# A change to a kernel

A Trainium2 kernel in raw Bass. Each change is traced through the code before it is run; then its result is given, and at the end why.

## The inputs

From the reference program:

~~~python
D_MODEL = 1024
BATCH = 1
SEQ = 256
DEPTH = 2
GRID_W = 64
CTX_LEN = 256
D_MIX = D_MODEL
HEAD_DIM = 64
CONV_CH = D_MIX // 4
CONV_K = 3
ATT_HEADS = D_MIX // 2 // HEAD_DIM
ATT_KV_HEADS = 2
ATT_GROUP = ATT_HEADS // ATT_KV_HEADS
WINDOW = 128
BLOCK = 128
GLA_HEADS = D_MIX // 4 // HEAD_DIM
GLA_DK = HEAD_DIM
GLA_DV = HEAD_DIM
GLA_RANK = 16
GLA_NORMALIZER = 16.0
GLA_CHUNK = 32
D_FF = ((8 * D_MODEL + 3 * 256 - 1) // (3 * 256)) * 256
N_MOD = 6
ROPE_BASE = 10000.0
EPS = 1e-6
COL_SIZES = (CONV_CH, CONV_CH, CONV_CH,
             ATT_HEADS * HEAD_DIM, ATT_KV_HEADS * HEAD_DIM, ATT_KV_HEADS * HEAD_DIM,
             GLA_HEADS * GLA_DK, GLA_HEADS * GLA_DK, GLA_HEADS * GLA_DV, GLA_HEADS * GLA_DV,
             2 * GLA_RANK)
N_IN = sum(COL_SIZES)
COL_SPLITS = tuple(int(v) for v in np.cumsum(COL_SIZES)[:-1])
N_MEM = 256
MLSTM_HEADS = 4
MLSTM_HEAD_DIM = D_MODEL // 16
MLSTM_WIDTH = MLSTM_HEADS * MLSTM_HEAD_DIM
MLSTM_CHUNK = 64
MLSTM_CONV = 4
def setup_inputs(seed=0):
    out = dict(first_inputs(seed))
    for name, value in second_inputs(seed + 1).items():
        if name != "x":
            out[name + "_2"] = value
    return out
def setup_inputs(seed=0):
    import zlib
    import numpy as np
    out = dict(_drawn_inputs(seed))
    spreads = {}
    factors = {'attn_sink': 3.886,
     'gla_norm_g': 3.989,
     'mlstm_b_i_2': 51.435,
     'conf_ln_b_2': 3.094,
     'norm_xattn_w_2': 3.54,
     'norm_final_w_2': 8.481,
     'mlstm_norm_w_2': 3.621}
    for name, (base, spread) in spreads.items():
        noise = np.random.default_rng([zlib.crc32(name.encode()), seed]).standard_normal(out[name].shape)
        drawn = base * np.exp(spread * noise) if base else spread * noise
        out[name] = __import__('jax').numpy.asarray(drawn.astype(out[name].dtype))
    for name, factor in factors.items():
        out[name] = (out[name] * factor).astype(out[name].dtype)
    return out
~~~

## The kernel

This version passes the check below. Parts that the changes do not touch are left out, as marked.

~~~python
from contextlib import ExitStack
import numpy as np
import concourse.bass as bass
from concourse import mybir
F32 = mybir.dt.float32
F32R = mybir.dt.float32r
U8 = mybir.dt.uint8
ALU = mybir.AluOpType
ACT = mybir.ActivationFunctionType
AX = mybir.AxisListType
P = 128
D = 1024
KT = D // P
T = 256
TT = T // P
EPS = 1e-6
DEPTH = 2
FF = 2816
FT = FF // P
HD = 64
N_EXP = 8
PIECE = 2048
SLOTS = 6
SPLITS = 3
AHEAD = 2
FFN_PIECES = FT + 2 * FT // 4
MOD_PIECES = 6 * D // 256
EARLY = 8
NEG = -1.0e30
# ... lines 30 to 32 left out
def vector_columns():
    at, n = {}, 0
    for layer in range(DEPTH):
        for name, width in B1_COLS.items():
            at[name, layer] = (n, n + width)
            n += width
    for layer in range(DEPTH):
# ... lines 40 to 57 stand in the diff
        def sb(name, shape, dt=F32, over=None):
            n = int(np.prod(shape[1:])) * (1 if dt == U8 else 4)
            at = place[over] if over else place["at"]
            if not over:
                place[name] = at
                place["at"] += -(-n // 32) * 32
            return nc.alloc_sbuf_tensor_at(name, shape, dt, offset=at)
        xT = sb("xT", [P, KT, 2 * T])
# ... lines 66 to 69 left out
        a_hi = sb("a_hi", [P, KT, 2 * T], F32R)
        Z = sb("Z", [P, FT * 2 * T])
        Zr = sb("Zr", [P, FT * 2 * T], F32R, over="Z")
        tok = sb("tok", [P, 4 * 384])
        ring = sb("ring", [P, SLOTS, PIECE])
        ring_lo = sb("ring_lo", [P, SLOTS, PIECE], F32R, over="ring")
        ring_hi = sb("ring_hi", [P, SPLITS, PIECE], F32R)
        cst = sb("cst", [P, N_CONST])
        vec = sb("vec", [P, N_VEC])
        lvl_mask = sb("lvl_mask", [P, 2 * LEVELS, P], U8)
# ... lines 80 to 87 stand in the diff
        psum = ctx.enter_context(nc.psum_tensor("psum", [P, 8, 512], F32))
        bank = [psum[:, i, :] for i in range(8)]
# ... lines 90 to 92 left out
        def const(name, lo=0, hi=None):
            a, b = CONST[name]
            return cst[:, a + lo:(b if hi is None else a + hi)]
        def v(name, layer=0, lo=0, hi=None):
            a, b = VEC[name, layer]
            return vec[:, a + lo:(b if hi is None else a + hi)]
        sems, seen = {}, {}
        def sem(name):
            if name not in sems:
                sems[name] = ctx.enter_context(nc.semaphore(name))
            return sems[name]
        def await_next(e, name, n=1):
            k = seen[e.engine, name] = seen.get((e.engine, name), 0) + n
            e.wait_ge(sem(name), k)
# ... lines 107 to 110 left out
        def link(e, ins):
            name = f"own_{str(e.engine).split('.')[-1]}"
            ins.then_inc(sem(name), 1)
            await_next(e, name)
        def phase_end(e):
            me = {nc.tensor.engine: "pe", nc.scalar.engine: "act", nc.vector.engine: "dve"}[e.engine]
            e.drain().then_inc(sem(f"phase_{me}"), 1)
            for other in ("pe", "act", "dve"):
# ... lines 119 to 145 stand in the diff
                ins.then_inc(sem(last_of), 1)
            elif stream["release"]:
                ins.then_inc(sem("piece_used"), 1)
                stream["release"] = False
            return ins
# ... lines 151 to 154 left out
        def pe_products(pe, groups, ready, who=None, between=lambda g: None):
            counts = {"act": base(pe, "product_out_act"), "dve": base(pe, "product_out_dve")}
            ends = []
            for g, (terms, rows_, n, _, held) in enumerate(groups):
# ... lines 159 to 163 left out
                for k, (stationary, moving) in enumerate(terms):
                    if g == 0:
                        await_next(pe, ready)
                    for i, (w, a) in enumerate(((hi, 0), (hi, 1), (lo, 0))):
                        last = k == len(terms) - 1 and i == 2
                        mm(pe, bank[g % 4][:, 0:n], stationary(w, a), moving(w, a), start=k == 0 and i == 0, stop=last,
                           last_of=f"product_in_{whose(g, who)}" if last else None)
# ... lines 171 to 174 left out
                ends.append((w, counts[w]))
# ... lines 176 to 185 stand in the diff
                await_next(e, f"product_in_{me}")
                for ev in evs:
                    if ev[0] == "copy":
                        _, out, scale, a, b = ev
# ... lines 190 to 220 left out
        def token_major(outs, first=0, lo=0, n=256, held="new"):
# ... lines 222 to 229 left out
        def pe_norm(pe, n0, n1):
            for k in range(KT):
# ... lines 232 to 240 stand in the diff
            act.activation(rs, rs, ACT.Exp, scale=-0.5).then_inc(sem("inverse_rms"), 1)
            for k in range(KT if split else 0):
                await_next(act, "normed")
                for a, b, gain, shift in segments:
                    if shift is not None:
                        ins = act.activation(hT[:, k, a:b], hT[:, k, a:b], ACT.Identity, bias=shift(k))
                if segments[0][3] is not None:
                    link(act, ins)
                act.activation(a_hi[:, k, n0:n1], hT[:, k, n0:n1], ACT.Copy).then_inc(sem("h_rounded"), 1)
        def dve_norm(dve, n0, n1, segments, split=True):
            def rest(k):
                await_next(dve, "h_rounded")
                dve.tensor_tensor(h_lo[:, k, n0:n1], hT[:, k, n0:n1], a_hi[:, k, n0:n1].bitcast(F32),
                                  ALU.subtract).then_inc(sem("h_split"), 1)
# ... lines 255 to 273 left out
                                  ALU.subtract).then_inc(sem("mix_split"), 1)
        THREE = ((0, 0), (0, 1), (1, 0))
        def hid(f, part, of=None):
# ... lines 277 to 323 left out
        def dve_ffn(dve, run, off, gains):
# ... lines 325 to 334 left out
            for j in range(FT // 2):
# ... lines 336 to 339 left out
                for q in range(4 * half, 4 * half + 4):
                    dve.wait_ge(sem("down"), run * 8 + q + 1)
                    ps, x = bank[4 + q % 4][:, 0:T], xT[:, q, off:off + T]
                    dve.scalar_tensor_tensor(x, ps, gains(q), x, ALU.mult, ALU.add).then_inc(sem("down_added"), 1)
# ... lines 344 to 350 stand in the diff
                if i < n:
                    u = units[i]
# ... lines 353 to 370 left out
                if i >= MIX:
# ... lines 372 to 375 left out
                    lo, hi = u["rows"]
                    for b, vt in enumerate(u["v"]):
# ... lines 378 to 386 stand in the diff
                if i < n:
                    u = units[i]
# ... lines 389 to 407 left out
                if i >= MIX:
                    u, j = units[i - MIX], i - MIX
                    act.wait_ge(sem("mixed"), mx + j + 1)
# ... lines 411 to 419 stand in the diff
                if i < n:
# ... lines 421 to 435 left out
                if i >= 1:
# ... lines 437 to 449 left out
                    elif u["sink"] is not None:
# ... lines 451 to 456 stand in the diff
            link(dve, dve.tensor_scalar(t, z, -1.0, None, ALU.mult))
# ... lines 458 to 462 left out
        def b1_groups(layer):
            n = 2 * T if layer == 0 else T
            zt = lambda i, b=n: Zt[:, i, 0:b]
            g = []
            for j, tiles in enumerate(((0, 1), (2, 3), (4, 5))):
                g += feature_major([zt(i) for i in tiles], 0, n)
            for tiles in ((6, 7), (8, 9)):
                g += feature_major([zt(i) for i in tiles], 0, n, HD ** -0.5)
            g += feature_major([zt(10, 2 * T)], 0, 2 * T)
            g += token_major([tok[:, t * 384:t * 384 + P] for t in range(4)], 0, P, P, "same")
            g += feature_major([zt(11), zt(12)], 0, n, HD ** -0.5)
            g += feature_major([zt(13, 2 * T), zt(14, 2 * T)], 0, 2 * T)
            g += token_major([tok[:, t * 384 + P:(t + 1) * 384] for t in range(4)])
            g += feature_major([zt(15), zt(16)], 0, n)
            g += feature_major([lrT(0), lrT(1)], 0, 2 * T, rows_=16)
            return g
# ... lines 479 to 560 stand in the diff
                     (lambda k, s=s: modT[:, layer, 24 * which + k, s:s + 1])) for s in range(n // T)]
            return segs
# ... lines 563 to 577 left out
                dve.tensor_tensor(t, bank[j % 4][:, 0:T], const("sin"), ALU.mult).then_inc(sem("rotated_read"), 1)
                link(dve, dve.tensor_tensor(z, z, const("cos"), ALU.mult))
# ... lines 580 to 594 left out
        def b1_units(layer):
            units = []
            for s in range(2 if layer == 0 else 1):
                for h in range(8):
                    g, t = divmod(h, 4)
                    r0 = g * HD
                    for q in range(TT):
                        tq = s * T + q * P
                        keys = (0, 2 * T) if s == 0 else (T, 2 * T)
                        nk = keys[1] - keys[0]
                        if s == 0:
                            mask = const("masks", 0, 512) if q == 1 else const("masks", 384, 896)
                        else:
                            mask = const("masks", 128, 384)
                        units.append(dict(apart=None,
                            scores=[(Zt[r0:r0 + HD, 6 + t, tq:tq + P], Zt[r0:r0 + HD, 10, keys[0]:keys[1]], nk)],
                            nk=nk, mask=mask, init=v("sink", layer, h, h + 1), sink=v("sink", layer, h, h + 1),
                            v=[tok[:, b * 384 + g * HD:b * 384 + (g + 1) * HD] for b in range(keys[0] // P, keys[1] // P)],
                            rows=((h % 2) * HD, (h % 2 + 1) * HD),
                            out=mixT[(h % 2) * HD:(h % 2 + 1) * HD, 2 + h // 2, tq:tq + P]))
            return units
# ... lines 616 to 761 left out
        def pe_gla_out(pe, layer):
# ... lines 763 to 765 left out
            for d in range(2):
                for i, t in enumerate(ORDER[d]):
# ... lines 768 to 774 left out
                    elif i > 0:
                        await_next(pe, "state")
                        pe.nop().then_inc(sem("state_used"), 1)
                    if i < 3:
# ... lines 779 to 783 left out
                        for c in range(2):
# ... lines 785 to 790 stand in the diff
                       tok[:, t * 384 + P + h * HD:t * 384 + P + (h + 1) * HD], gA[:, t, h, :],
                       start=False, stop=True, skip_group_check=True, last_of="gla_sum" if h == 3 else None)
            phase_end(pe)
        def act_gla_out(act, layer):
# ... lines 795 to 800 left out
            for d in range(2):
                for i, t in enumerate(ORDER[d][:3]):
# ... lines 803 to 807 left out
                                             bias=gB[d][:, c, edge:edge + 1])
# ... lines 809 to 814 stand in the diff
# ... lines 815 to 821 left out
            for d in range(2):
                for i, t in enumerate(ORDER[d][:3]):
# ... lines 824 to 829 left out
                    for c in range(2):
                        for r in range(2):
                            rr = slice(r * HD, (r + 1) * HD)
                            s = gS[rr, d, c, rr]
                            ins = dve.scalar_tensor_tensor(s, s, gD[rr, d, t, c:c + 1],
                                                           bank[5][rr, c * P + r * HD:c * P + (r + 1) * HD],
                                                           ALU.mult, ALU.add)
# ... lines 837 to 842 stand in the diff
            return n, Z[:, 0:2 * n].rearrange("p (c n) -> p c n", c=2)
# ... lines 844 to 877 left out
        def out_groups(kts, n, gains, per_piece):
            res = []
            for d in range(KT):
                c = d % per_piece
                w_ = per_piece * P
                terms = [((lambda w, _, k=k, c=c: w[:, k * w_ + c * P:k * w_ + (c + 1) * P]),
                          (lambda _, p, k=k: mix(p, k, 0, n))) for k in range(kts)]
                evs = [("resid", xT[:, d, s * T:(s + 1) * T], gains(d, s), s * T, (s + 1) * T) for s in range(n // T)]
                res.append((terms, P, n, evs, "new" if c == 0 else "same"))
            return res
# ... lines 888 to 1014 left out
                dve.tensor_scalar(B[:, j, 0:P], const("strict"), f[0], None, ALU.mult)
# ... lines 1016 to 1020 left out
                    dve.scalar_tensor_tensor(B[:, j, 0:P], const("ident"), i[0], B[:, j, 0:P], ALU.mult, ALU.add)
                    dve.scalar_tensor_tensor(B[:, j, 256:384], const("ident"), i[1], B[:, j, 256:384],
                                             ALU.mult, ALU.add)
# ... lines 1024 to 1204 left out
                dve.tensor_scalar(select[:, t, :], const("iota"), pos, None, ALU.is_equal)
                ins = dve.tensor_scalar(select_w[:, t, :], const("iota"), pos, GT[:, t, e],
                                        ALU.is_equal, ALU.mult)
# ... lines 1208 to 1281 left out
        def dve_expert(dve, pre, r, i, it, following):
            for j in range(PAIRS + 1):
# ... lines 1284 to 1292 left out
                if j >= 1:
                    dve.wait_ge(sem(pre + "_rounded"), r * PAIRS + j)
                    parts = Zr[:, (j - 1) * 4 * P:j * 4 * P].rearrange("p (c u n) -> p c u n", c=2, u=2)
                    dve.tensor_tensor(parts[:, :, 1, :], bank[2 + (j - 1) % 2][:, 0:T].rearrange("p (c n) -> p c n", c=2),
                                      parts[:, :, 0, :].bitcast(F32), ALU.subtract).then_inc(sem(pre + "_hidden"), 1)
                if j == 2:
                    dve_add_scattered(dve, pre, r)
            for j in range(PAIRS):
                split_ahead(dve, "dve", it=it)
                if j == 0:
                    dve_select(dve, pre, r + 1, following)
# ... lines 1304 to 1310 stand in the diff
                for i in range(2):
# ... lines 1312 to 1336 stand in the diff
                stream["release"] = False
# ... lines 1338 to 1340 left out
        def gate_gain(layer, which):
            return lambda d, s: modT[:, layer, 16 + 24 * which + d, s:s + 1]
# ... lines 1343 to 1359 stand in the diff
            for s in range(n_pieces % SLOTS):
                sp.wait_ge(sem("piece_used"), (rounds - 1) * SLOTS + s + 1)
                load(rounds * SLOTS + s, s)
            sp.wait_ge(sem("phase_dve"), EXPERT_PHASES)
            with sp.If(sp.value_load(overflow[0:1, 0:1], min_val=0, max_val=1) > 0):
                again = N_EXP * FFN_PIECES
                with sp.Fori(0, again // SLOTS, 1) as r:
                    for s in range(SLOTS):
                        sp.wait_ge(sem("piece_used"), n_pieces + r * SLOTS + s - SLOTS + 1)
                        load(r * SLOTS + (n_pieces + s - again), (n_pieces + s) % SLOTS)
            sp.nop()
            sp.wait_ge(sem("y_ready"), 1)
            sp.dma_start(y_out, hT[:, :, 0:T]).then_inc(sem("y_stored"), 16)
            sp.wait_ge(sem("y_stored"), 16)
        @block.tensor
        def _(pe):
# ... lines 1376 to 1398 stand in the diff
                if layer == 0:
# ... lines 1400 to 1406 left out
                pe_products(pe, b2_groups(layer), "h_split", B2_WHO)
# ... lines 1408 to 1414 left out
                pe_products(pe, out_groups(KT, T, one, 2), "mix_split", "dve")
                phase_end(pe)
                pe_norm(pe, 0, 2 * T)
                pe_products(pe, x_groups(layer), "h_split")
# ... lines 1419 to 1421 left out
                pe_products(pe, out_groups(4, T, one, 4), "mix_split", "dve")
# ... lines 1423 to 1428 left out
                    pe_products(pe, router_groups(), "h_split")
# ... lines 1430 to 1439 left out
        def _(act):
# ... lines 1441 to 1464 stand in the diff
                if layer == 0:
# ... lines 1466 to 1508 left out
        def _(dve):
# ... lines 1510 to 1534 stand in the diff
                if layer == 0:
# ... lines 1536 to 1583 left out
        def _(pool):
# ... lines 1585 to 1593 stand in the diff
    c["ident"] = np.eye(P)
    c["mean"] = np.full((P, P), 1.0 / D)
    c["head_mean"] = (r[:, None] // HD == r[None, :] // HD) / HD
    c["tri"] = r[:, None] <= r[None, :]
# ... lines 1598 to 1604 stand in the diff
        if m % 32 < 16:
# ... lines 1606 to 1610 left out
    after = np.where(r[None, :] >= r[:, None], 0.0, NEG)
    upto = np.where(r[None, :] <= r[:, None], 0.0, NEG)
# ... lines 1613 to 1630 left out
def by_columns(w, width=256):
    k, n = w.shape
    return w.reshape(k // P, P, n // width, width).transpose(2, 1, 0, 3).reshape(-1, P, PIECE)
def ffn_pieces(gate, up, down):
    g = gate.reshape(KT, P, FT, P).transpose(2, 1, 0, 3)
# ... lines 1636 to 1646 stand in the diff
def rows(x):
    x = np.asarray(x).reshape(1, -1)
    return np.broadcast_to(x, (P, x.shape[1]))
def kernel(**inputs):
    import concourse.bacc as bacc
# ... lines 1652 to 1667 stand in the diff
        w = i["w_in_2"][l]
# ... lines 1669 to 1679 left out
    vec = np.zeros((P, N_VEC), np.float32)
    def put(name, layer, cols):
        a, b = VEC[name, layer]
        vec[:, a:b] = cols
    for l in range(DEPTH):
# ... lines 1685 to 1700 left out
        put("norm_mem", l, columns(i["norm_mem_w_2"][l]))
# ... lines 1702 to 1708 stand in the diff
    consts, level_masks = constants()
    def turned(x):
# ... lines 1711 to 1717 stand in the diff
        A[name] = nc.dram_tensor(f"in_{name}", a.shape, mybir.dt.from_np(a.dtype), kind="ExternalInput").ap()
# ... lines 1719 to 1723 left out
~~~

## The check

Each version is built for the chip and then run in the instruction-level simulator with its race detector on. The run must end, and the outputs must be finite and agree with the reference within bounds. A version can fail by a data race, a semaphore race, a deadlock, NaN or inf, wrong values, a read of memory that it has not written, or a refusal by the build. The simulator fills memory that was never written with NaN and refuses most reads of bytes that still belong to an earlier tile. The race detector takes semaphore waits and drains, with what follows from them, as order. Queue order serves between TensorE's matmuls and transposes, except in the row-tile case below; on another engine it does not order a compute instruction's write after an earlier compute instruction's read, whatever the distance. It also counts as data races, when nothing orders them, two engines on one PSUM bank and 32-partition quadrant, reads included; two matmuls from different row tiles of one tiling mode into one bank and quadrant; and two Pool instructions in which different Q7 cores both read or both write the same 16 partitions, the cores being counted from each operand's start partition. A wait on an engine's compute instruction covers its earlier compute instructions. Most reads of SBUF or PSUM bytes last written under another tensor's name are refused, padding included.

## Change 1, to the kernel above

~~~diff
--- before.py
+++ after.py
@@ -40,18 +40,27 @@
         for name, width in B2_COLS.items():
             at[name, layer] = (n, n + width)
             n += width
-    for name, width in dict(final1=8, final2=8, c=16).items():
+    for name, width in dict(final1=8, final2=8).items():
         at[name, 0] = (n, n + width)
         n += width
     return at, n
 VEC, N_VEC = vector_columns()
 CONST = {}
 N_CONST = 0
-for _name, _w in (("ident", P), ("mean", P), ("head_mean", P), ("tri", P), ("tri_r", P), ("ones", P),
-                  ("strict", P), ("rot", P), ("pair", 2), ("iota", P), ("masks", 7 * P), ("cos", T), ("sin", T)):
+for _name, _w in (("mean", P), ("pair", 2), ("ident", P), ("head_mean", P), ("tri", P), ("tri_r", P), ("ones", P),
+                  ("strict", P), ("rot", P), ("iota", P), ("masks", 7 * P), ("cos", T), ("sin", T)):
     CONST[_name] = (N_CONST, N_CONST + _w)
     N_CONST += _w
 LEVELS = 7
+N_FIRST = CONST["pair"][1]
+MID = 2 * MOD_PIECES - 2 * EARLY
+FIRST_SPLITS = 11
+def stream_kinds():
+    return ["mod"] * EARLY + ["split"] * FIRST_SPLITS + ["mod"] * (MID + EARLY)
+def split_place(s):
+    kinds = stream_kinds()
+    at = [n for n, kind in enumerate(kinds) if kind == "split"]
+    return at[s] if s < len(at) else s - len(at) + len(kinds)
 def build(nc, A, y_out):
     with ExitStack() as ctx:
         place = {"at": -(-nc.sbuf_base // 32) * 32}
@@ -80,8 +89,9 @@
         gate_w = sb("gate_w", [17, DEPTH, 2, 256])
         modT = sb("modT", [P, DEPTH, 48, 2])
         a1 = sb("a1", [P, DEPTH, 2, KT, 2])
-        c_mat = sb("c_mat", [P, KT, 4], F32R)
-        mod_rows = sb("mod_rows", [4, 2, 256])
+        c_in = sb("c_in", [P, KT * 2])
+        c_mat = sb("c_mat", [P, KT, 32])
+        rows_a = sb("rows_a", [P, 16, 256], over="a_hi")
         sc = sb("sc", [P, 96])
         overflow = sb("overflow", [P, 1], mybir.dt.int32)
         assert place["at"] <= nc.sbuf_usable_end
@@ -119,27 +129,35 @@
                 if other != me:
                     await_next(e, f"phase_{other}")
         n_pieces = A["stream"].shape[0]
-        stream = {"n": 0, "release": False}
-        splits = {}
+        stream = {"n": 0, "s": 0, "release": False}
+        splits, wanted = {}, {}
         LOOP = 2 * FFN_PIECES
         def piece_slot(pe, it=0):
+            n, s = stream["n"], stream["s"]
+            stream["n"] += 1
+            stream["s"] += 1
+            pe.wait_ge(sem("piece_split"), s + 1 + it * LOOP)
+            return ring_hi[:, s % SPLITS, :], ring_lo[:, n % SLOTS, :]
+        def whole_slot(pe):
             n = stream["n"]
             stream["n"] += 1
-            pe.wait_ge(sem("piece_split"), n + 1 + it * LOOP)
-            return ring_hi[:, n % SPLITS, :], ring_lo[:, n % SLOTS, :]
-        def split_ahead(e, who, more=1, it=0):
-            more += 0 if who in splits else AHEAD
-            for n in range(splits.get(who, 0), splits.get(who, 0) + more):
-                raw, hi, lo = ring[:, n % SLOTS, :], ring_hi[:, n % SPLITS, :], ring_lo[:, n % SLOTS, :]
+            pe.wait_ge(sem(f"piece_in_{n % SLOTS}"), 16 * (n // SLOTS + 1))
+            return ring[:, n % SLOTS, :]
+        def split_ahead(e, who, more=1, it=0, upto=None):
+            wanted[who] = wanted.get(who, AHEAD) + more
+            end = wanted[who] if upto is None else min(wanted[who], upto)
+            for s in range(splits.get(who, 0), end):
+                n = split_place(s)
+                raw, hi, lo = ring[:, n % SLOTS, :], ring_hi[:, s % SPLITS, :], ring_lo[:, n % SLOTS, :]
                 if who == "act":
                     e.wait_ge(sem(f"piece_in_{n % SLOTS}"), 16 * (n // SLOTS + 1) + it * (16 * LOOP // SLOTS))
-                    if n >= SPLITS:
-                        e.wait_ge(sem("piece_used"), n - SPLITS + 1 + it * LOOP)
+                    if s >= SPLITS:
+                        e.wait_ge(sem("piece_used"), split_place(s - SPLITS) + 1 + it * LOOP)
                     e.activation(hi, raw, ACT.Copy).then_inc(sem("piece_rounded"), 1)
                 else:
-                    e.wait_ge(sem("piece_rounded"), n + 1 + it * LOOP)
+                    e.wait_ge(sem("piece_rounded"), s + 1 + it * LOOP)
                     e.tensor_tensor(lo, raw, hi.bitcast(F32), ALU.subtract).then_inc(sem("piece_split"), 1)
-            splits[who] = splits.get(who, 0) + more
+            splits[who] = end
         def mm(pe, *args, last_of=None, **kw):
             ins = pe.matmul(*args, **kw)
             if last_of:
@@ -176,10 +194,10 @@
                 between(g)
             for w, k in counts.items():
                 seen[pe.engine, f"product_out_{w}"] = k
-        def take_products(e, me, groups, who=None, between=lambda g: None):
+        def take_products(e, me, groups, who=None, between=lambda g: None, upto=None):
             for g, (_, rows_, n, evs, held) in enumerate(groups):
                 if held == "new":
-                    split_ahead(e, me)
+                    split_ahead(e, me, upto=upto)
                 if whose(g, who) != me:
                     between(g)
                     continue
@@ -232,9 +250,12 @@
                 await_next(pe, "squared")
                 mm(pe, bank[0][:, n0:n1], const("mean"), hT[:, k, n0:n1], start=k == 0, stop=k == KT - 1,
                    last_of="mean_square" if k == KT - 1 else None)
-        def act_norm(act, n0, n1, segments, split=True):
+        def act_squares(act, n0, n1):
             for k in range(KT):
                 act.activation(hT[:, k, n0:n1], xT[:, k, n0:n1], ACT.Square).then_inc(sem("squared"), 1)
+        def act_norm(act, n0, n1, segments, split=True, squares=True):
+            if squares:
+                act_squares(act, n0, n1)
             await_next(act, "mean_square")
             rs = mixT[:, 0, n0:n1]
             link(act, act.activation(rs, bank[0][:, n0:n1], ACT.Ln, bias=EPS))
@@ -344,7 +365,7 @@
         BUF, TURN, MIX = 4, 2, 3
         S = [hT[:, i, 0:512] for i in range(BUF)]
         PT = [hT[:, BUF + i, 0:512] for i in range(2)]
-        def pe_attention(pe, units):
+        def pe_attention(pe, units, between=lambda i: None):
             n = len(units)
             s_rd, p_rdy, pt_cp, o_cp = (base(pe, x) for x in ("scores_read", "probs", "probs_turned", "heads_out"))
             for i in range(n + MIX):
@@ -378,9 +399,10 @@
                         last = b == len(u["v"]) - 1
                         mm(pe, bank[4 + j % 2][lo:hi, 0:P], vt, PT[j % 2][:, b * P:(b + 1) * P],
                            start=b == 0, stop=last, last_of="mixed" if last else None)
+                between(i)
             for x in ("scores_read", "probs", "probs_turned", "heads_out"):
                 advance(pe, x, n)
-        def act_attention(act, units):
+        def act_attention(act, units, between=lambda i: None):
             n = len(units)
             nm, td, mx = (base(act, x) for x in ("neg_max", "turned", "mixed"))
             for i in range(n + MIX):
@@ -411,9 +433,10 @@
                     lo, hi = u["rows"]
                     act.activation(u["out"], bank[4 + j % 2][lo:hi, 0:P], ACT.Copy)\
                        .then_inc(sem("heads_out"), 1)
+                between(i)
             for x in ("neg_max", "turned", "mixed"):
                 advance(act, x, n)
-        def dve_attention(dve, units):
+        def dve_attention(dve, units, between=lambda i: None):
             n = len(units)
             so, ex, td = (base(dve, x) for x in ("scores", "exps", "turned"))
             for i in range(n + 1):
@@ -451,6 +474,8 @@
                         link(dve, dve.tensor_tensor(den, den, sc[:, col + 3:col + 4], ALU.add))
                     link(dve, dve.reciprocal(sc[:, col + 5:col + 6], den))
                     dve.tensor_scalar(Sj, Sj, sc[:, col + 5:col + 6], None, ALU.mult).then_inc(sem("probs"), 1)
+                between(i)
+            between(n + 1)
             for x in ("scores", "exps", "turned"):
                 advance(dve, x, n)
         def dve_log_sigmoid_a(dve, z, t):
@@ -479,82 +504,84 @@
         lr_ones = Zt[0:32, 17:19, :]
         def lrT(d):
             return Zt[0:16, 17 + d, :]
-        class Mod:
-            def __init__(self, e, me, first, n):
-                self.e, self.me, self.first, self.n, self.k = e, me, first, n, 0
-            def step(self):
-                k, self.k = self.k, self.k + 1
-                if self.me == "pe" and k <= self.n:
-                    pe_mod_step(self.e, self.first, self.n, k)
-                elif self.me != "pe" and k < self.n:
-                    split_ahead(self.e, self.me)
-                    if self.me == "act":
-                        act_mod_rows(self.e, self.first + k)
-            def among(self, groups, steps=1):
-                def between(g):
-                    if g + 1 == len(groups) or groups[g + 1][4] == "new":
-                        for _ in range(steps):
-                            self.step()
-                return between
-            def finish(self):
-                while self.k <= self.n:
-                    self.step()
-                if self.me == "dve":
-                    dve_mod_take(self.e, self.first, self.n)
-        def pe_mod_step(pe, first, n, k):
-            m = first + k
-            if k >= 1:
-                pe.wait_ge(sem("mod_rows"), m)
+        def pe_mod_piece(pe, m):
+            w = whole_slot(pe)
+            if m >= 2:
+                pe.wait_ge(sem("mod_rows"), m - 1)
+            for k in range(KT):
+                q = slice(k % 4 * 32, k % 4 * 32 + 32)
+                mm(pe, bank[6 + m % 2][q, 0:256], c_mat[:, k, :], w[:, k * 256:(k + 1) * 256], start=k < 4, stop=k >= 4,
+                   last_of="mod_sums" if k == KT - 1 else None)
+            stream["release"] = True
+        def act_mod_rows(act, m, first, rows_at):
+            act.wait_ge(sem("mod_sums"), m + 1)
+            act.activation(rows_at[:, m - first, :], bank[6 + m % 2][:, 0:256], ACT.Copy).then_inc(sem("mod_rows"), 1)
+        def pe_mod_columns(pe, first, n, rows_at):
+            pe.wait_ge(sem("mod_rows"), first + n)
+            for m in range(first, first + n):
                 for j in range(2):
-                    mm(pe, bank[7][:, 4 * (k - 1) + 2 * j:4 * (k - 1) + 2 * j + 2],
-                       mod_rows[:, (m - 1) % 2, j * P:(j + 1) * P],
-                       cst[0:4, CONST["pair"][0]:CONST["pair"][1]], start=True, stop=True,
-                       last_of="mod_columns" if j == 1 else None)
-            if k < n:
-                w = piece_slot(pe)
-                for kt in range(KT):
-                    for part in range(2):
-                        last = kt == KT - 1 and part == 1
-                        mm(pe, bank[6][0:4, 0:256], c_mat[:, kt, :], w[part][:, kt * 256:(kt + 1) * 256],
-                           start=kt == 0 and part == 0, stop=last, last_of="mod_sums" if last else None)
-                stream["release"] = True
-        def act_mod_rows(act, m):
-            act.wait_ge(sem("mod_sums"), m + 1)
-            if m >= 2:
-                act.wait_ge(sem("mod_columns"), m - 1)
-            act.activation(mod_rows[:, m % 2, :], bank[6][0:4, 0:256], ACT.Copy).then_inc(sem("mod_rows"), 1)
+                    mm(pe, bank[7][:, 4 * m + 2 * j:4 * m + 2 * j + 2], rows_at[:, m - first, j * P:(j + 1) * P],
+                       const("pair"), start=True, stop=True,
+                       last_of="mod_columns" if m == first + n - 1 and j == 1 else None)
         def dve_mod_take(dve, first, n):
+            await_next(dve, "mod_columns")
             layer, p = divmod(first, MOD_PIECES)
-            dve.wait_ge(sem("mod_columns"), first + n)
             link(dve, dve.tensor_tensor(modT[:, layer, 2 * p:2 * (p + n), :],
-                                        bank[7][:, 0:4 * n].rearrange("p (j s) -> p j s", s=2),
+                                        bank[7][:, 4 * first:4 * (first + n)].rearrange("p (j s) -> p j s", s=2),
                                         v("b_mod", layer, 2 * p, 2 * (p + n)).unsqueeze(2).to_broadcast([P, 2 * n, 2]),
                                         ALU.add))
+            dve.nop().then_inc(sem("mod_taken"), 1)
             for i, name in ((0, "norm1"), (1, "norm2")):
                 lo = 8 + 24 * i
                 if 2 * p <= lo < 2 * (p + n):
-                    dve.scalar_tensor_tensor(a1[:, layer, i, :, :], modT[:, layer, lo:lo + 8, :], 1.0,
-                                             v(name, layer).unsqueeze(2).to_broadcast([P, KT, 2]),
-                                             ALU.add, ALU.mult)
-        def pe_mod(pe):
-            await_next(pe, "c_split")
-            Mod(pe, "pe", 0, EARLY).finish()
-            phase_end(pe)
-        def act_mod(act):
-            act.wait_ge(sem("vectors_in"), 16 * N_LOADS)
-            link(act, act.activation(v("c"), v("c"), ACT.Silu))
-            c = v("c").rearrange("p (k s) -> p k s", s=2)
-            act.activation(c_mat[:, :, 0:2], c, ACT.Copy).then_inc(sem("c_rounded"), 1)
-            Mod(act, "act", 0, EARLY).finish()
-            phase_end(act)
-        def dve_mod(dve):
-            dve.wait_ge(sem("vectors_in"), 16 * N_LOADS)
-            dve.tensor_copy(lvl_mask[:, :, :].rearrange("p l n -> p (l n)"), Z[:, 0:2 * LEVELS * P])
-            await_next(dve, "c_rounded")
-            dve.tensor_tensor(c_mat[:, :, 2:4], v("c").rearrange("p (k s) -> p k s", s=2),
-                              c_mat[:, :, 0:2].bitcast(F32), ALU.subtract).then_inc(sem("c_split"), 1)
-            Mod(dve, "dve", 0, EARLY).finish()
-            phase_end(dve)
+                    ins = dve.scalar_tensor_tensor(a1[:, layer, i, :, :], modT[:, layer, lo:lo + 8, :], 1.0,
+                                                   v(name, layer).unsqueeze(2).to_broadcast([P, KT, 2]),
+                                                   ALU.add, ALU.mult)
+                    link(dve, ins)
+        MID_BATCHES = ((EARLY, MOD_PIECES - EARLY), (MOD_PIECES, MID - (MOD_PIECES - EARLY)))
+        LAST_MOD = 2 * MOD_PIECES - EARLY
+        def pe_first(pe):
+            pe.wait_ge(sem("c_cleared"), 1)
+            await_next(pe, "c_ready")
+            pe.wait_ge(sem("consts_in"), 16)
+            for m in range(4):
+                pe_mod_piece(pe, m)
+            pe_norm(pe, 0, 2 * T)
+            for m in range(4, EARLY):
+                pe_mod_piece(pe, m)
+            pe_mod_columns(pe, 0, EARLY, rows_a)
+        def act_first(act):
+            act.wait_ge(sem("c_in"), 16)
+            act.wait_ge(sem("c_cleared"), 1)
+            act.activation(c_mat[:, :, 0:2], c_in[:, :].rearrange("p (k s) -> p k s", s=2), ACT.Silu)\
+               .then_inc(sem("c_ready"), 1)
+            act_mod_rows(act, 0, 0, rows_a)
+            act_mod_rows(act, 1, 0, rows_a)
+            act.wait_ge(sem("x_in"), 32)
+            act_squares(act, 0, 2 * T)
+            for m in range(2, EARLY):
+                act_mod_rows(act, m, 0, rows_a)
+        def dve_first(dve):
+            dve.memset(c_mat[:, :, :], 0.0).then_inc(sem("c_cleared"), 1)
+            dve.wait_ge(sem("vectors_in"), 16)
+            dve_mod_take(dve, 0, EARLY)
+            dve.wait_ge(sem("x_in"), 32)
+        def pe_mod_mid(pe, i):
+            if i < MID:
+                if i == MOD_PIECES - EARLY + 1:
+                    pe.wait_ge(sem("mod_taken"), 2)
+                pe_mod_piece(pe, EARLY + i)
+            for first, n in MID_BATCHES:
+                if i + EARLY == first + n:
+                    pe_mod_columns(pe, first, n, rows_a)
+        def act_mod_mid(act, i):
+            for first, n in MID_BATCHES:
+                if first <= i - 1 + EARLY < first + n:
+                    act_mod_rows(act, i - 1 + EARLY, first, rows_a)
+        def dve_mod_mid(dve, i):
+            for first, n in MID_BATCHES:
+                if i + EARLY == first + n + 1:
+                    dve_mod_take(dve, first, n)
         def b1_segments(layer, which, n):
             segs = [(s * T, (s + 1) * T,
                      (lambda k, s=s: a1[:, layer, which, k, s:s + 1]),
@@ -785,6 +812,10 @@
                             mm(pe, bank[5][:, c * P:(c + 1) * P], gKt[:, c * P:(c + 1) * P],
                                tok[:, t * 384 + P + c * P:t * 384 + P + (c + 1) * P], start=True, stop=True,
                                last_of="state_step" if c == 1 else None)
+                    if layer == 0:
+                        pe_mod_piece(pe, LAST_MOD + 4 * d + i)
+            if layer == 0:
+                pe_mod_columns(pe, LAST_MOD, EARLY, rows_a)
             for t in outs:
                 for h in range(4):
                     mm(pe, bank[t][(h % 2) * HD:(h % 2 + 1) * HD, (h // 2) * P:(h // 2 + 1) * P],
@@ -809,6 +840,11 @@
                     ins.then_inc(sem("key_exp"), 1)
                     await_next(act, "keys_turned")
                     act.activation(gKt, bank[4][:, 0:256], ACT.Copy).then_inc(sem("keys_copied"), 1)
+                    if layer == 0:
+                        act_mod_rows(act, LAST_MOD + 3 * d + i, LAST_MOD, rows_a)
+            if layer == 0:
+                for m in (6, 7):
+                    act_mod_rows(act, LAST_MOD + m, LAST_MOD, rows_a)
             advance(act, "keys_decayed", 1)
             phase_end(act)
         def dve_gla_out(dve, layer):
@@ -837,6 +873,8 @@
                     link(dve, ins)
                     dve.nop().then_inc(sem("state"), 1)
                 await_next(dve, "state_used")
+            if layer == 0:
+                dve_mod_take(dve, LAST_MOD, EARLY)
             phase_end(dve)
         def gla_o(layer):
             n = 2 * T if layer == 0 else T
@@ -1304,7 +1342,7 @@
                 if j == PAIRS // 2 + 1:
                     dve_gather(dve, pre, r + 1)
         def pe_experts(pe, pre, first):
-            n0 = stream["n"]
+            n0, s0 = stream["n"], stream["s"]
             pe_gather(pe, pre, 0)
             release_now(pe)
             with pe.Fori(0, N_EXP // 2, 1) as e:
@@ -1312,25 +1350,25 @@
                     pe_expert(pe, pre, e * 2 + i, i, e + first)
                 release_now(pe)
             pe_scatter(pe, pre, N_EXP, 0)
-            stream["n"] = n0
+            stream["n"], stream["s"] = n0, s0
         def act_experts(act, pre, first):
-            n0 = splits["act"]
+            n0, w0 = splits["act"], wanted["act"]
             for _ in range(2):
                 act.nop().then_inc(sem(pre + "_y_copied"), 1)
             act_gather(act, pre, 0, 0)
             with act.Fori(0, N_EXP // 2, 1) as e:
                 for i in range(2):
                     act_expert(act, pre, e * 2 + i, i, e + first)
-            splits["act"] = n0
+            splits["act"], wanted["act"] = n0, w0
         def dve_experts(dve, pre, first):
-            n0 = splits["dve"]
+            n0, w0 = splits["dve"], wanted["dve"]
             dve_select(dve, pre, 0, slice(0, 1))
             dve_gather(dve, pre, 0)
             with dve.Fori(0, N_EXP // 2, 1) as e:
                 for i in range(2):
                     dve_expert(dve, pre, e * 2 + i, i, e + first, bass.ds(e * 2 + i + 1, 1))
             dve_add_scattered(dve, pre, N_EXP)
-            splits["dve"] = n0
+            splits["dve"], wanted["dve"] = n0, w0
         def release_now(pe):
             if stream["release"]:
                 pe.drain().then_inc(sem("piece_used"), 1)
@@ -1343,17 +1381,26 @@
         block = ctx.enter_context(nc.Block())
         @block.sync
         def _(sp):
-            for name, dst in (("xT", xT[:, :, 0:T]), ("ctxT", xT[:, :, T:2 * T]), ("vectors", vec[:, :]),
-                              ("constants", cst[:, :]), ("level_masks", Z[:, 0:2 * LEVELS * P]),
-                              ("gate_w", gate_w[:, :, :, :])):
-                sp.dma_start(dst, A[name]).then_inc(sem("vectors_in"), 16)
+            sp.dma_start(c_in[:, :], A["c"]).then_inc(sem("c_in"), 16)
+            sp.dma_start(cst[:, 0:N_FIRST], A["constants"][:, 0:N_FIRST]).then_inc(sem("consts_in"), 16)
             def load(n, s):
                 src = A["stream"][n] if isinstance(n, int) else A["stream"][bass.ds(n, 1)].rearrange("o p c -> (o p) c")
                 sp.dma_start(ring[:, s, :], src).then_inc(sem(f"piece_in_{s}"), 16)
-            for s in range(SLOTS):
-                load(s, s)
+            for n in range(2 * SLOTS):
+                if n == 2:
+                    sp.dma_start(xT[:, :, 0:T], A["xT"]).then_inc(sem("x_in"), 16)
+                    sp.dma_start(xT[:, :, T:2 * T], A["ctxT"]).then_inc(sem("x_in"), 16)
+                if n == 4:
+                    sp.dma_start(vec[:, :], A["vectors"]).then_inc(sem("vectors_in"), 16)
+                if n >= SLOTS:
+                    sp.wait_ge(sem("piece_used"), n - SLOTS + 1)
+                load(n, n % SLOTS)
+                if n == EARLY:
+                    sp.dma_start(cst[:, N_FIRST:N_CONST], A["constants"][:, N_FIRST:N_CONST]).then_inc(sem("rest_in"), 16)
+                    sp.dma_start(Z[:, 0:2 * LEVELS * P], A["level_masks"]).then_inc(sem("rest_in"), 16)
+                    sp.dma_start(gate_w[:, :, :, :], A["gate_w"]).then_inc(sem("rest_in"), 16)
             rounds = n_pieces // SLOTS
-            with sp.Fori(1, rounds, 1) as r:
+            with sp.Fori(2, rounds, 1) as r:
                 for s in range(SLOTS):
                     sp.wait_ge(sem("piece_used"), (r - 1) * SLOTS + s + 1)
                     load(r * SLOTS + s, s)
@@ -1376,23 +1423,19 @@
             for layer in range(DEPTH):
                 n = 2 * T if layer == 0 else T
                 if layer == 0:
-                    pe_mod(pe)
-                pe_norm(pe, 0, 2 * T)
-                groups, mod = b1_groups(layer), Mod(pe, "pe", layer * MOD_PIECES + EARLY, MOD_PIECES - EARLY)
-                pe_products(pe, groups, "h_split", None, mod.among(groups))
-                mod.finish()
+                    pe_first(pe)
+                else:
+                    pe_norm(pe, 0, 2 * T)
+                pe_products(pe, b1_groups(layer), "h_split")
                 phase_end(pe)
                 pe_rope(pe, layer)
-                pe_attention(pe, b1_units(layer))
+                pe_attention(pe, b1_units(layer), (lambda i: pe_mod_mid(pe, i)) if layer == 0 else lambda i: None)
                 phase_end(pe)
                 pe_gla_gates(pe, layer)
                 pe_gla_levels(pe, layer)
                 pe_gla_out(pe, layer)
                 pe_gla_norm(pe, layer)
-                groups, mod = out_groups(KT, n, gate_gain(layer, 0), 2), Mod(pe, "pe", MOD_PIECES, EARLY)
-                pe_products(pe, groups, "mix_split", "dve", mod.among(groups, 2) if layer == 0 else lambda g: None)
-                if layer == 0:
-                    mod.finish()
+                pe_products(pe, out_groups(KT, n, gate_gain(layer, 0), 2), "mix_split", "dve")
                 phase_end(pe)
                 pe_norm(pe, 0, n)
                 pe_ffn(pe, 2 * layer, first=True)
@@ -1441,24 +1484,19 @@
             for layer in range(DEPTH):
                 n = 2 * T if layer == 0 else T
                 if layer == 0:
-                    act_mod(act)
-                act_norm(act, 0, 2 * T, b1_segments(layer, 0, 2 * T))
-                groups, mod = b1_groups(layer), Mod(act, "act", layer * MOD_PIECES + EARLY, MOD_PIECES - EARLY)
-                take_products(act, "act", groups, None, mod.among(groups))
-                mod.finish()
+                    act_first(act)
+                act_norm(act, 0, 2 * T, b1_segments(layer, 0, 2 * T), squares=layer > 0)
+                take_products(act, "act", b1_groups(layer), upto=FIRST_SPLITS if layer == 0 else None)
                 phase_end(act)
                 act_rope(act, layer)
-                act_attention(act, b1_units(layer))
+                act_attention(act, b1_units(layer), (lambda i: act_mod_mid(act, i)) if layer == 0 else lambda i: None)
                 phase_end(act)
                 act_gla_gates(act, layer)
                 act_gla_levels(act, layer)
                 act_gla_out(act, layer)
                 act_gla_norm(act, layer)
                 act_split_mix(act, KT, n)
-                groups, mod = out_groups(KT, n, gate_gain(layer, 0), 2), Mod(act, "act", MOD_PIECES, EARLY)
-                take_products(act, "act", groups, "dve", mod.among(groups, 2) if layer == 0 else lambda g: None)
-                if layer == 0:
-                    mod.finish()
+                take_products(act, "act", out_groups(KT, n, gate_gain(layer, 0), 2), "dve")
                 phase_end(act)
                 act_norm(act, 0, n, b1_segments(layer, 1, n))
                 act_ffn(act, 2 * layer)
@@ -1510,25 +1548,23 @@
             for layer in range(DEPTH):
                 n = 2 * T if layer == 0 else T
                 if layer == 0:
-                    dve_mod(dve)
+                    dve_first(dve)
                 dve_norm(dve, 0, 2 * T, b1_segments(layer, 0, 2 * T))
-                dve.memset(lr_ones, 1.0)
-                groups, mod = b1_groups(layer), Mod(dve, "dve", layer * MOD_PIECES + EARLY, MOD_PIECES - EARLY)
-                take_products(dve, "dve", groups, None, mod.among(groups))
-                mod.finish()
+                if layer == 0:
+                    dve.wait_ge(sem("rest_in"), 48)
+                    link(dve, dve.tensor_copy(lvl_mask[:, :, :].rearrange("p l n -> p (l n)"), Z[:, 0:2 * LEVELS * P]))
+                dve.memset(lr_ones, 1.0).then_inc(sem("masks_taken"), 1)
+                take_products(dve, "dve", b1_groups(layer), upto=FIRST_SPLITS if layer == 0 else None)
                 phase_end(dve)
                 dve_rope_conv(dve, layer)
-                dve_attention(dve, b1_units(layer))
+                dve_attention(dve, b1_units(layer), (lambda i: dve_mod_mid(dve, i)) if layer == 0 else lambda i: None)
                 phase_end(dve)
                 dve_gla_gates(dve, layer)
                 dve_gla_levels(dve, layer)
                 dve_gla_out(dve, layer)
                 dve_gla_norm(dve, layer)
                 dve_split_mix(dve, KT, n)
-                groups, mod = out_groups(KT, n, gate_gain(layer, 0), 2), Mod(dve, "dve", MOD_PIECES, EARLY)
-                take_products(dve, "dve", groups, "dve", mod.among(groups, 2) if layer == 0 else lambda g: None)
-                if layer == 0:
-                    mod.finish()
+                take_products(dve, "dve", out_groups(KT, n, gate_gain(layer, 0), 2), "dve")
                 phase_end(dve)
                 dve_norm(dve, 0, n, b1_segments(layer, 1, n))
                 dve_ffn(dve, 2 * layer, 0, lambda q: gate_gain(layer, 1)(q, 0))
@@ -1585,9 +1621,8 @@
             for other in ("pe", "act", "dve"):
                 pool.wait_ge(sem(f"phase_{other}"), B1_PHASES)
             pool.dma_start(xT[:, :, T:2 * T], A["memT"]).then_inc(sem("mem_in"), 16)
-N_LOADS = 6
-EXPERT_PHASES = 42
-B1_PHASES = 19
+EXPERT_PHASES = 41
+B1_PHASES = 18
 def constants():
     r = np.arange(P)
     c = {}
@@ -1598,7 +1633,7 @@
     c["tri_r"] = r[:, None] >= r[None, :]
     c["ones"] = np.ones((P, P))
     c["strict"] = r[:, None] > r[None, :]
-    c["pair"] = (r[:, None] % 2 == np.arange(2)[None, :]) & (r[:, None] < 4)
+    c["pair"] = r[:, None] % 32 == np.arange(2)[None, :]
     c["iota"] = np.tile(r, (P, 1))
     rot = np.zeros((P, P))
     for m in range(P):
@@ -1636,11 +1671,6 @@
     u = up.reshape(KT, P, FT, P).transpose(2, 1, 0, 3)
     d = down.reshape(FT, P, 2, 512).transpose(2, 0, 1, 3).reshape(2 * FT // 4, 4, P, 512).transpose(0, 2, 1, 3)
     return [np.concatenate([g, u], 3).reshape(FT, P, PIECE), d.reshape(-1, P, PIECE)]
-def among(main, other, steps):
-    res = []
-    for k in range(len(main)):
-        res += [main[k:k + 1], other[k * steps:(k + 1) * steps]]
-    return np.concatenate(res + [other[len(main) * steps:]], 0)
 def columns(x, tile=P):
     x = np.asarray(x)
     return x.reshape(-1, P).T
@@ -1652,16 +1682,16 @@
     from concourse.bass_utils import run_bass_kernel_spmd
     i = {k: np.asarray(a) for k, a in inputs.items()}
     pieces = []
-    early_mod = [by_columns(i["w_mod"][1])[0:EARLY], np.zeros((0, P, PIECE), np.float32)]
+    mods = np.concatenate([by_columns(i["w_mod"][l]) for l in range(DEPTH)], 0)
     heads = np.array([64 * h + k for t in range(4) for h in (t, t + 4) for k in range(64)])
     for l in range(DEPTH):
         w = i["w_in"][l]
         none = np.zeros((D, 112), np.float32)
         w = np.concatenate([w[:, 0:768], w[:, 768:1280][:, heads], w[:, 1280:2576], none, w[:, 2576:2592], none], 1)
-        mod = by_columns(i["w_mod"][l])
         if l == 0:
-            pieces.append(mod[0:EARLY])
-        pieces += [among(by_columns(w), mod[EARLY:], 1), among(by_columns(i["w_out"][l]), early_mod[l], 2)]
+            pieces += [mods[0:EARLY], by_columns(w), mods[EARLY:], by_columns(i["w_out"][l])]
+        else:
+            pieces += [by_columns(w), by_columns(i["w_out"][l])]
         for _ in range(2 if l == 0 else 1):
             pieces += ffn_pieces(i["w_up"][l][:, 0:FF], i["w_up"][l][:, FF:2 * FF], i["w_down"][l])
     for l in range(DEPTH):
@@ -1702,7 +1732,7 @@
         put("norm_ffn", l, columns(i["norm_ffn_w_2"][l]))
     put("final1", 0, columns(i["final_norm_g"]))
     put("final2", 0, columns(i["norm_final_w_2"]))
-    put("c", 0, np.stack([columns(i["c"][0]), columns(i["c_ctx"])], 2).reshape(P, 16))
+    c_both = np.stack([columns(i["c"][0]), columns(i["c_ctx"])], 2).reshape(P, 16)
     gate_w = np.zeros((17, DEPTH, 2, 256), np.float32)
     gate_w[0:16] = i["gla_gate_w"].transpose(2, 0, 1, 3)
     gate_w[16] = i["gla_gate_b"]
@@ -1711,7 +1741,7 @@
         return np.ascontiguousarray(x.T.reshape(KT, P, T).transpose(1, 0, 2))
     arrays = dict(
         stream=np.concatenate(pieces, 0), xT=turned(i["x"][0]), ctxT=turned(i["ctx"][0]), memT=turned(i["mem_2"][0]),
-        vectors=vec, constants=consts, level_masks=level_masks, gate_w=gate_w)
+        c=c_both, vectors=vec, constants=consts, level_masks=level_masks, gate_w=gate_w)
     nc = bacc.Bacc("TRN2", target_bir_lowering=False, num_devices=1)
     A = {}
     for name, a in arrays.items():
~~~

### Trace

1. Hunks in order.
 - Vector table loses `c`. `CONST` puts `mean`, `pair` first, so N_FIRST=130. New MID=32, FIRST_SPLITS=11, `split_place`.
 - `c_in`, 32-wide `c_mat`, and `rows_a` over `a_hi` replace `mod_rows`.
 - The stream has two counters, n (ring slot) and s (split). `whole_slot` is new, and `split_ahead` gains `upto`.
 - `act_squares` is split out of `act_norm`. Attention gets `between`.
 - Mod pieces use banks 6 and 7 and semaphores `mod_sums`, `mod_rows`, `mod_columns`, `mod_taken`.
 - `gla_out` takes the last 8 pieces. Expert loops save s and `wanted`.
 - Loads get `c_in`, `consts_in`, `x_in`, `vectors_in`, `rest_in`. The loop starts at round 2.
 - Main loops lose `Mod`. Phase counts drop by one. `pair` and the host stream order change.

2. Stream order. The host gives 8 mod pieces, then w_in: 768+512+1296+112+16+112=2816 columns, 11 pieces, then mods 8..47 (40), then w_out. "new" groups in `b1_groups`: 3+2+1 (tile 10, tokens held "same")+1+1+1+1+1=11. PE takes n=0..7, 8..18, 19..50 (32 in attention), 51..58 (gla_out), then w_out at 59. `split_place(11)` = 11-11+59 = 59. They agree, and the total piece count is unchanged.

3. Split counters. After layer 0's first products `wanted`=2+11=13, capped at 11. The first w_out group raises it to 14, so s=11,12,13 are split. s=14 waits `piece_used` ≥ split_place(11)+1=60, the previous user of ring_hi slot 2. LOOP=66 divides by 6 and 3, so the expert slots stay aligned.

4. Loader. n=6..11 wait `piece_used` ≥ n-5; the loop from r=2 waits (r-1)*6+s+1, the same rule. Load 8 needs 3 releases: piece 3's first matmul gives the third. Load 9 needs the fourth, from `pe_norm`'s first matmul, whose x was queued at n=2. The `rest_in` DMAs follow load 8, so nothing circular forms.

5. `pe_first`. Piece 2 waits `mod_rows` 1 and piece 3 waits 2; ACT gives rows 0 and 1 before the squares. The norm then needs squares, which need only `x_in` 32. Piece 4 waits 3, which is row 2 after the squares. Columns wait 8. ACT's `mean_square` wait comes after its rows, and PE produced it earlier. This runs through.

6. Is c right? DVE clears `c_mat`; ACT waits `c_cleared` and writes columns 0:2; PE waits both. Column tiles at 0/32/64/96 are each started by k<4 and accumulated by k+4. The Trainium skill's PSUM page says clearing goes by bank and the 32-partition quadrants written, so tiles do not disturb each other. All 128 partitions are written, 30 of each 32 with zeros. `pair` r%32==j sums the four. Output starts of 0, 32, 64 and 96 are legal by the Trainium skill's TensorE page. All row groups are full, so no two row tiles meet.

7. PSUM reuse. Piece m writes bank 6+m%2 after `mod_rows` ≥ m-1, meaning row m-2 was copied. Columns write bank 7 at 4m (at most 192) after all the batch's rows are copied. Could piece 9 overwrite bank 7 before DVE's first take? The take precedes `h_split`, which PE awaits. Piece 25 (i=17) waits `mod_taken` 2, raised after DVE's linked take. Piece 24 at i=16 uses bank 6, safely.

8. `rows_a` reuse at the batch edge. At i=16 PE issues piece 24 and only then columns(8,16). ACT's row 24 goes into `rows_a[:,0]` and waits only `mod_sums` 25, which piece 24 supplies. Can it overwrite what the columns read? ACT writes it in `between(17)`, after `act.wait_ge(sem("mixed"), mx + j + 1)` with j=14, so mixed 15. PE issues unit 14's mix in iteration 17, after the columns. That wait covers them, so the row is safe.

9. Attention ends. n=32, PE and ACT run i=0..34. Columns(24,16) fall at i=32 and ACT's row 39 at i=32. DVE takes at i=17 and 33; the loop ends at 32 and `between(n + 1)` supplies 33. PE at 17 waits for DVE's 17, whose scores 17 PE issued before and whose exps 17 came from ACT's iteration 16. No cycle appears. Bank choices for scores and turned probabilities are in left-out lines; mix uses 4 and 5.

10. `gla_out`. PE pieces 40+4d+i run to 47; ACT rows 40+3d+i, then 46 and 47. Piece 45 in (1,1) needs row 43, written in ACT (1,0) after piece 43. Piece 47 needs row 45 from ACT (1,2), whose `keys_turned` PE gives before piece 46. Columns wait 48; ACT's tail gives it. The DVE take precedes `phase_end`.

11. Batches into modT: 0:16, 16:48, then layer 1's 0:32, 32:48. `lo`=8 and 32 each fall in exactly one batch per layer, so a1 is filled once each. Layer 0's first norm needs shift 0:8 and a1 from 8:16: available.

12. `rows_a` over `a_hi`. `act_norm` writes `a_hi` after `normed`, which follows DVE's wait on `mod_columns`. Later `a_hi` is rewritten by rounding before it is read. Attention and gla_out sit between products and the mix split. Whether gla scratch lies in `a_hi` is in left-out lines.

13. `masks_taken` is incremented and no printed line waits on it. Level masks lie in Z[:,0:1792], which ACT's product copies overwrite, and `h_split` comes before DVE's copy. Is ACT's write ordered? PE's first product also waits `piece_split` ≥ 1, now incremented only inside DVE's `take_products`, after the copy and the memset. ACT waits `product_in_act`. Ordered, with `lr_ones` covered likewise.

14. The removed phase_end and `vectors_in` waits. PE uses only `mean` and `pair` early, under `consts_in`. Other constants and gate_w reach PE and ACT through the phase after DVE's `rest_in` 48. `vec` is first read by DVE after its wait. Both norm engines wait `x_in` 32, the total of two DMAs. The counts 41 and 18 match one removed phase.

15. Releases: each `pe_mod_piece` begins with a matmul without `last_of`, so a pending release is never lost; columns do the same. Space falls: 2048 bytes go, 960 come.

16. Weighing. No printed fault remains. The riskiest new access is row 24 into `rows_a[:,0]`, closed by ACT's `mixed` wait of iteration 17; next is Z, closed by `piece_split`. What stays open is hidden use of banks 6 and 7 in attention and gla_out, and of `a_hi` there. The forecast is a pass.

Verdict before the run: it passes the check (chance of passing: 77 in 100).

### Result

The version passed the check. It also gave the right result on a Trainium2 chip.

## Why change 1 passed

A near version failed with a data race:

~~~text
PsumBankConflict: PSUM bank conflict (core 0): DVE READ(psum) and the earlier PE WRITE(psum) both use PSUM bank 7, partitions 0-31, and nothing orders them: the earlier instruction is PE instruction #1056 and engine DVE is only synchronized with PE instructions through #1043.
Prior Instruction I-1512 :  PE Matmult out=[dt.float32@psum_set+3584:[[4096, 32], [1, 256]]] in=[dt.float32@ring_58_set+1024:[[12288, 128], [1, 256]], dt.float32@c_mat_68_set+128:[[256, 128], [1, 32]]] start_tensor_calc=False stop_tensor_calc=True tile_size=(128, 32) tile_position=(0, 0) 
[cut]
~~~

From that version to this one:

~~~diff
--- before.py
+++ after.py
@@ -531,4 +531,5 @@
                                         v("b_mod", layer, 2 * p, 2 * (p + n)).unsqueeze(2).to_broadcast([P, 2 * n, 2]),
                                         ALU.add))
+            dve.nop().then_inc(sem("mod_taken"), 1)
             for i, name in ((0, "norm1"), (1, "norm2")):
                 lo = 8 + 24 * i
@@ -568,4 +569,6 @@
         def pe_mod_mid(pe, i):
             if i < MID:
+                if i == MOD_PIECES - EARLY + 1:
+                    pe.wait_ge(sem("mod_taken"), 2)
                 pe_mod_piece(pe, EARLY + i)
             for first, n in MID_BATCHES:
~~~

Bank 7 does two jobs. `pe_mod_columns` leaves each batch's columns there, and every odd mod piece overwrites its columns 0 to 255. The tightest place is i=17 in attention. PE has just issued the columns of pieces 8 to 23 at i=16, and DVE reads them in `dve_mod_take` at its own i=17. PE's next odd piece is 25. The only other guard of the bank in `pe_mod_piece`, `mod_rows` ≥ 24, speaks of ACT's copies and not of DVE.

`pe.wait_ge(sem("mod_taken"), 2)` closes this. The second increment stands on a nop behind the linked add, so DVE's read has completed.

The near version lacks exactly this increment and wait. Its message reports a DVE read of bank 7 and a PE write that nothing orders. The write has ring offset 1024 and `c_mat` offset 128, so it is k=4 in ring slot 0. Piece 25 fits: n=19+17=36, slot 0, odd, so it is the likely writer. The message names neither the piece nor the DVE instruction. The deciding rule, one bank and quadrant used by two engines without order, comes from the message and the PSUM skill page, which calls it a hardware error.

The trace in hindsight. The forecast was right. Step 7 decided it: it named piece 25 at i=17, the wait for `mod_taken` 2 and the linked take, and noted that piece 24 uses bank 6. Step 16 ranked `rows_a[:,0]` as the riskiest access; the near version's run concerns bank 7 instead.

False: step 15, "2048 bytes go". `vec` also loses its 16 `c` columns, 64 bytes, so 2112 go against 960 that come.

Step 9's scores and exps order and step 12's gla scratch rested on left-out lines. The pass settles, for the simulator's checks, the open doubts about banks 6 and 7 and about `a_hi`; the correct result on the chip shows no harm in that run.

To carry over. When matrix work is interleaved into another phase and one PSUM bank serves both as accumulator and as a hand-over buffer, check that the next write to that bank waits for the engine that reads the hand-over. A wait on the engine that empties the accumulator does not by itself cover it.
